# A change to a kernel

A Trainium2 kernel in Tile for eight cores. Each change is traced through the code before it is run; then its result is given, and at the end why.

## The inputs

From the reference program:

~~~python
D_MODEL = 2048
BATCH = 1
SEQ = 512
DEPTH = 1
CHUNK = 64
HEAD_DIM = 128
N_HEADS_SB = 8
N_HEADS_FOX = 8
W_SB = N_HEADS_SB * HEAD_DIM
W_FOX = N_HEADS_FOX * HEAD_DIM
MIX_WIDTH = W_SB + W_FOX
IN_COLS = 3 * W_SB + 3 * W_FOX + N_HEADS_FOX
D_FF = 4 * D_MODEL
Q_BLOCK = 128
EPS = 1e-6
kernel_name = "hybrid_stickbreaking_fox_block"
_drawn_inputs = setup_float32
def setup_float32(seed: int = 0) -> dict:
    key = jax.random.key(0)
    ks = jax.random.split(key, 12)
    f32 = jnp.float32
    x = jax.random.normal(ks[0], (BATCH, SEQ, D_MODEL), f32)
    g_attn = 1.0 + 0.05 * jax.random.normal(ks[1], (DEPTH, D_MODEL), f32)
    w_in = jax.random.normal(ks[2], (DEPTH, D_MODEL, IN_COLS), f32) * D_MODEL ** -0.5
    b_f = jax.random.uniform(ks[3], (DEPTH, N_HEADS_FOX), f32, 1.0, 4.0)
    g_out_sb = 1.0 + 0.05 * jax.random.normal(ks[4], (DEPTH, W_SB), f32)
    g_out_fox = 1.0 + 0.05 * jax.random.normal(ks[5], (DEPTH, W_FOX), f32)
    w_out = jax.random.normal(ks[6], (DEPTH, MIX_WIDTH, D_MODEL), f32) * MIX_WIDTH ** -0.5
    g_mlp = 1.0 + 0.05 * jax.random.normal(ks[7], (DEPTH, D_MODEL), f32)
    w_up = jax.random.normal(ks[8], (DEPTH, D_MODEL, D_FF), f32) * D_MODEL ** -0.5
    w_down = jax.random.normal(ks[9], (DEPTH, D_FF, D_MODEL), f32) * D_FF ** -0.5
    g_final = 1.0 + 0.05 * jax.random.normal(ks[10], (D_MODEL,), f32)
    return {"x": x, "g_attn": g_attn, "w_in": w_in, "b_f": b_f,
            "g_out_sb": g_out_sb, "g_out_fox": g_out_fox, "w_out": w_out,
            "g_mlp": g_mlp, "w_up": w_up, "w_down": w_down, "g_final": g_final}
def setup_float32(seed=0):
    import zlib
    import numpy as np
    out = dict(_drawn_inputs(seed))
    spreads = {}
    factors = {}
    for name, (base, spread) in spreads.items():
        noise = np.random.default_rng([zlib.crc32(name.encode()), seed]).standard_normal(out[name].shape)
        drawn = base * np.exp(spread * noise) if base else spread * noise
        out[name] = __import__('jax').numpy.asarray(drawn.astype(out[name].dtype))
    for name, factor in factors.items():
        out[name] = (out[name] * factor).astype(out[name].dtype)
    return out
def setup_inputs():
    return {k: jnp.asarray(v).astype(jnp.bfloat16) for k, v in setup_float32(0).items()}
~~~

## The kernel

This version passes the check below. Parts that the changes do not touch are left out, as marked.

~~~python
import numpy as np
from concourse import mybir, bass
BF = mybir.dt.bfloat16
F32 = mybir.dt.float32
ACT = mybir.ActivationFunctionType
OP = mybir.AluOpType
AX = mybir.AxisListType
EPS = 1e-6
SCALE = 128 ** -0.5
BIG = -1.0e30
SSP = 1
def input_shard_spec():
    a = ("core_a", "core_b", "hbm")
    return {"x": (None, None, a), "g_attn": (None, a), "w_up": (None, None, a), "w_down": (None, a, None)}
def kernel(tc, ins, outs):
    nc = tc.nc
    x, w_in, w_out = ins["x"], ins["w_in"], ins["w_out"]
    w_up, w_down = ins["w_up"], ins["w_down"]
    out = outs[0]
    G8 = [list(range(8))]
    sp_pid = nc.sync.partition_id()
    tab = np.zeros((128, 16), np.float32)
    for p in range(128):
        tab[p, p % 16] = 1.0
    tab_d = nc.inline_tensor(tab)
    from contextlib import ExitStack
    es = ExitStack()
    with es:
        cp = es.enter_context(tc.sbuf_pool(name="cp", bufs=1))
        wp = es.enter_context(tc.sbuf_pool(name="wp", bufs=1))
        rp = es.enter_context(tc.sbuf_pool(name="rp", bufs=1))
        sp = es.enter_context(tc.sbuf_pool(name="sp", bufs=2))
        pp = es.enter_context(tc.psum_pool(name="pp", bufs=1))
        def ps(shape, dt=F32):
            return pp.tile(shape, dt, tag="mm", name="mm", bufs=2)
        def pz(shape, dt=F32):
            return pp.tile(shape, dt, tag="pz", name="pz", bufs=4)
        def pt_(shape, dt=F32):
            return pp.tile(shape, dt, tag="pt", name="pt", bufs=2)
        nc.scalar.preload_act_table_set("natural_log_exp_and_others")
        es.enter_context(tc.manual_schedule(engines={mybir.EngineType.PE, mybir.EngineType.DVE, mybir.EngineType.Activation, mybir.EngineType.SP}))
        early = tc.sbuf_pool(name="early", bufs=1)
        ep = early.__enter__()
        xr = ep.tile([128, 4, 256], BF, name="xr")
        grow = cp.tile([34, 128], BF, name="grow")
        garow = cp.tile([2, 128], BF, name="garow")
        nc.scalar.dma_start(out=xr[:, 0:2, :], in_=x[0, 0:256, :].rearrange("(b t) d -> t b d", b=2))
        nc.scalar.dma_start(out=garow[:], in_=ins["g_attn"][0].rearrange("(k p) -> k p", p=128))
        nc.scalar.dma_start(out=xr[:, 2:4, :], in_=x[0, 256:512, :].rearrange("(b t) d -> t b d", b=2))
        nc.scalar.dma_start(out=grow[0:16, :], in_=ins["g_mlp"][0].rearrange("(k p) -> k p", p=128))
        nc.scalar.dma_start(out=grow[18:34, :], in_=ins["g_final"][:].rearrange("(k p) -> k p", p=128))
        sq = ep.tile([128, 4, 2, 128], BF, name="xsq")
        xg = ep.tile([128, 4, 2, 128], BF, name="xg")
        def load_w(dst, col, n=128, parts=1, sel=None):
            st = 16 // parts
            for a in range(0, 16, st) if sel is None else (sel * st,):
                nc.sync.dma_start(
                    out=dst[:, a:a + st, :],
                    in_=w_in[0, a * 128:(a + st) * 128, bass.ds(sp_pid * n + col, n)]
                    .rearrange("(k p) c -> p k c", p=128))
        wq_s = ep.tile([128, 16, 128], BF, name="wq_s")
        wk_s = ep.tile([128, 16, 128], BF, name="wk_s")
        wq_f = ep.tile([128, 16, 128], BF, name="wq_f")
        wk_f = ep.tile([128, 16, 128], BF, name="wk_f")
        wvf = ep.tile([128, 16, 129], BF, name="wvf")
        wvs = ep.tile([128, 16, 128], BF, name="wvs")
        load_w(wq_s[:], 0, parts=2, sel=0)
        load_w(wk_s[:], 1024, parts=2, sel=0)
        tabs = cp.tile([128, 16], F32, name="tabs")
        bfr = cp.tile([128, 1], BF, name="bfr")
        wo = wp.tile([128, 2, 2048], BF, name="wo")
        wu = [wp.tile([128, 16, 256], BF, name=f"wu{c}") for c in range(4)]
        def loads_2():
            load_w(wq_f[:], 3072, parts=2)
            load_w(wvf[:, :, 0:128], 5120)
            nc.sync.dma_start(out=grow[16:17, :], in_=ins["g_out_sb"][0:1, bass.ds(sp_pid * 128, 128)])
            nc.sync.dma_start(out=grow[17:18, :], in_=ins["g_out_fox"][0:1, bass.ds(sp_pid * 128, 128)])
            load_w(wvf[:, :, 128:129], 6144, 1)
            nc.sync.dma_start(out=bfr[:], in_=ins["b_f"][0, bass.ds(sp_pid, 1)].partition_broadcast(128))
            load_w(wk_f[:], 4096)
            load_w(wvs[:], 2048)
            nc.sync.dma_start(out=tabs[:], in_=tab_d[:])
            nc.sync.dma_start(out=wo[:, 0, :], in_=w_out[0, bass.ds(sp_pid * 128, 128), :])
            nc.sync.dma_start(out=wo[:, 1, :], in_=w_out[0, bass.ds(sp_pid * 128 + 1024, 128), :])
            for c in range(4):
                nc.sync.dma_start(out=wu[c][:], in_=w_up[0, :, c * 256:(c + 1) * 256].rearrange("(k p) c -> p k c", p=128))
        wz = cp.tile([128, 512], BF, name="wz")
        nc.vector.memset(wz[:], 0.0)
        g = nc.gpsimd
        ones = cp.tile([128, 128], BF, name="ones")
        g.memset(ones[:], 1.0)
        ident = cp.tile([128, 128], BF, name="ident")
        g.affine_select(out=ident[:], in_=ones[:], pattern=[[-1, 128]], compare_op=OP.is_equal,
                        fill=0.0, base=0, channel_multiplier=1)
        onesf = cp.tile([128, 128], F32, name="onesf")
        g.memset(onesf[:], 1.0)
        identf = cp.tile([128, 128], F32, name="identf")
        g.affine_select(out=identf[:], in_=onesf[:], pattern=[[-1, 128]], compare_op=OP.is_equal,
                        fill=0.0, base=0, channel_multiplier=1)
        epsb = cp.tile([128, 1], F32, name="epsb")
        g.memset(epsb[:], EPS)
        bf32 = cp.tile([128, 1], F32, name="bf32")
        esel = cp.tile([128, 16], BF, name="esel")
        def warm(n, w=512):
            if n:
                p = pt_([128, 512])
                for _ in range(n):
                    nc.tensor.matmul(p[:, 0:w], lhsT=wz[:, 0:128], rhs=wz[:, 0:w], start=True, stop=True)
        warm(5)
        gT = cp.tile([128, 2], F32, name="gT")
# ... lines 111 to 113 left out
        hh = [rp.tile([128, 2, 8, 16, 16], BF, name=f"hh{h}") for h in range(2)]
        xrT = cp.tile([128, 16, 64], BF, name="xrT")
        xraw = ep.tile([128, 8, 2, 4, 16], BF, name="xraw")
        hx = ep.tile([128, 4, 16, 128], BF, name="hx")
        ssr = ep.tile([SSP, 512], BF, name="ssr")
        ssg = ep.tile([8 * SSP, 512], BF, name="ssg")
        rB = ep.tile([128, 512], F32, name="rB")
        rC = cp.tile([128, 4], F32, name="rC")
        def hT(k, b0, b1):
            return hx[:, b0, k] if b1 == b0 + 1 else hx[:, b0:b1, k]
        def gather_x(cc):
            ps4 = []
            def gather(b):
                view = hx[:, b].rearrange("p (r a) t -> p r (a t)", r=8)
                inc = cc.remote_dma_broadcast_einops(view, xg[:, b].rearrange("p a t -> p (a t)"),
                                                     remote_sem=cc.sems[8 + b], repeat="R p f -> S p R f")
                cc.wait_inc(cc.sems[8 + b], inc, acquire=[view])
            for b in range(4):
                p = pz([128, 2, 128])
# ... lines 133 to 148 left out
            inc = cc.remote_dma_broadcast_einops(ssg[:], ssr[:], remote_sem=cc.sems[12], repeat="R p f -> S (R p) f")
            cc.wait_inc(cc.sems[12], inc, acquire=[ssg[:]])
            gather(2)
            gather(3)
# ... lines 153 to 160 left out
        def token_scales():
            p = pz([128, 512])
            nc.tensor.matmul(p[:], lhsT=ones[0:8 * SSP, :], rhs=ssg[:], start=True, stop=True)
            pc = pt_([128, 4])
            for b in range(4):
                nc.tensor.matmul(pc[:, b:b + 1], lhsT=ssg[:, b * 128:(b + 1) * 128], rhs=ones[0:8 * SSP, 0:1],
                                 start=(b == 0), stop=True, skip_group_check=True)
            for src, dst in ((p, rB), (pc, rC)):
                nc.scalar.activation(dst[:], src[:], ACT.Ln, bias=epsb[:], scale=1.0 / (2048 * SSP))
                nc.scalar.activation(dst[:], dst[:], ACT.Exp, scale=-0.5)
        def residual(cc):
            nc.scalar.copy(xraw[0:1, 0, 0, 0, 0:1], xraw[0:1, 0, 0, 0, 0:1])
            view = xrT[:].rearrange("p (r a) c -> p r (a c)", r=8)
            inc = cc.remote_dma_broadcast_einops(view, xraw[:].rearrange("p s a b t -> p s (a b t)"),
                                                 remote_sem=cc.sems[13], rearrange="R p S f -> S p R f")
            cc.wait_inc(cc.sems[13], inc, acquire=[view])
        gT2 = cp.tile([128, 34], F32, name="gT2")
        def gains2():
            gp2 = pt_([128, 64], BF)
            nc.tensor.transpose(gp2[:, 0:34], grow[:, :], ident[0:34, 0:34])
            nc.vector.tensor_copy(gT2[:], gp2[:, 0:34])
        qs = cp.tile([128, 512], BF, name="qs")
        ks = cp.tile([128, 512], BF, name="ks")
        qf = cp.tile([128, 512], BF, name="qf")
        kf = cp.tile([128, 512], BF, name="kf")
        vs = [cp.tile([128, 128], BF, name=f"vs{i}") for i in range(4)]
        vf = [cp.tile([128, 128], BF, name=f"vf{i}") for i in range(4)]
        fl = [cp.tile([128, 2], F32, name=f"fl{h}") for h in range(2)]
        def qkv_pair():
            pq, pk = ps([128, 512]), ps([128, 512])
            def part(p, w, k0, k1, b0, b1):
                for k in range(k0, k1):
                    nc.tensor.matmul(p[:, b0 * 128:b1 * 128], lhsT=w[:, k, :], rhs=hT(k, b0, b1),
                                     start=(k == 0 and b0 == 0), stop=True, skip_group_check=True)
# ... lines 195 to 203 left out
            nc.vector.tensor_tensor(out=ks[:], in0=pk[:], in1=rB[:], op=OP.mult)
        def qkv_qf(hook):
            p = ps([128, 512])
            for k in range(16):
                nc.tensor.matmul(p[:], lhsT=wq_f[:, k, :], rhs=hT(k, 0, 4), start=(k == 0), stop=(k == 15))
                if k == 7:
                    hook()
            yield
            nc.vector.scalar_tensor_tensor(out=qf[:], in0=p[:], scalar=SCALE, in1=rB[:], op0=OP.mult, op1=OP.mult)
        def qkv_kf(h):
            p = ps([128, 256])
            w = slice(h * 256, (h + 1) * 256)
            for k in range(16):
                nc.tensor.matmul(p[:], lhsT=wk_f[:, k, :], rhs=hT(k, 2 * h, 2 * h + 2), start=(k == 0), stop=(k == 15))
            yield
            nc.vector.tensor_tensor(out=kf[:, w], in0=p[:], in1=rB[:, w], op=OP.mult)
        def qkv_v(i, fox_side, act=False, bank=ps, hook=None):
            h, b = i // 2, i % 2
            n = 129 if fox_side else 128
# ... lines 223 to 237 left out
        crow = [cp.tile([128, 128], BF, name=f"crow{h}") for h in range(2)]
        chls = [cp.tile([128, 128], BF, name=f"chl{h}") for h in range(2)]
        for h in range(2):
            g.memset(chls[h][:], 0.0)
        def gates(h):
            ab = sp.tile([128, 2], F32, tag="g_ab", name="g_ab")
            nc.scalar.activation(ab[:], fl[h][:], ACT.Abs)
            e = sp.tile([128, 2], F32, tag="g_e", name="g_e")
            nc.scalar.activation(e[:], ab[:], ACT.Exp, scale=-1.0)
            l = sp.tile([128, 2], F32, tag="g_l", name="g_l")
            nc.scalar.activation(l[:], e[:], ACT.Ln, bias=1.0)
            yield
            lf = sp.tile([128, 2], F32, tag="g_lf", name="g_lf")
            nc.vector.scalar_tensor_tensor(out=lf[:], in0=fl[h][:], scalar=0.0, in1=l[:], op0=OP.min, op1=OP.subtract)
            hib = cp.tile([128, 2], BF, name=f"lfh{h}")
            nc.vector.tensor_copy(hib[:], lf[:])
            lob = cp.tile([128, 2], BF, name=f"lfl{h}")
# ... lines 255 to 271 left out
        mixT = cp.tile([128, 4, 2, 128], BF, name="mixT")
        def head_out(h, head, o, rs, bs=(0, 1)):
            n = len(bs)
            ss = sp.tile([128, n], F32, tag="hss", name="hss", bufs=4)
            for m, b in enumerate(bs):
                junk = sp.tile([128, 128], BF, tag="hj", name="hj")
                nc.scalar.activation(junk[:], o[:, m, :], ACT.Square, accum_out=ss[:, m:m + 1],
                                     **({} if rs is None else {"scale": rs[:, b:b + 1]}))
            lnv = sp.tile([128, n], F32, tag="hln", name="hln", bufs=4)
            nc.scalar.activation(lnv[:], ss[:], ACT.Ln, bias=epsb[:], scale=1.0 / 128)
            r = sp.tile([128, n], F32, tag="hr", name="hr", bufs=4)
            nc.scalar.activation(r[:], lnv[:], ACT.Exp, scale=-0.5)
            yield
            on = sp.tile([128, n, 128], BF, tag="on", name="on", bufs=4)
# ... lines 286 to 303 left out
        def sb(h):
# ... lines 305 to 320 left out
            def chain(jp):
                ab = sp.tile([128, 2, 256], F32, tag="ab", name="ab")
                nc.scalar.activation(ab[:], zp[jp][:], ACT.Abs)
                nc.scalar.activation(ab[:], ab[:], ACT.Exp, scale=-1.0)
                nc.scalar.activation(ab[:], ab[:], ACT.Ln, bias=1.0)
                abt[jp] = ab
            def split(jp):
                s = sp.tile([128, 2, 256], F32, tag="spl", name="spl")
                nc.vector.scalar_tensor_tensor(out=s[:], in0=zp[jp][:], scalar=0.0, in1=abt[jp][:], op0=OP.max, op1=OP.add)
                th = sp.tile([128, 2, 256], BF, tag="sphi", name="sphi", bufs=3)
                nc.vector.tensor_copy(th[:], s[:])
                tl = sp.tile([128, 2, 256], BF, tag="splo", name="splo", bufs=3)
                nc.vector.tensor_tensor(out=tl[:], in0=s[:], in1=th[:], op=OP.subtract)
                hi[jp] = th
                lo[jp] = tl
# ... lines 336 to 343 left out
            for jp in reversed(range(n2)):
# ... lines 345 to 356 left out
                a = sp.tile([128, 2, 256], BF, tag="aT", name="aT", bufs=3)
# ... lines 358 to 373 left out
        def fox(h):
            nm = sp.tile([128, 2], F32, tag="nm", name="nm")
            p = sp.tile([128, 2, 512], BF, tag="pf", name="pf")
            s = sp.tile([128, 2], F32, tag="psm", name="psm")
# ... lines 378 to 409 left out
            pT = sp.tile([128, 7, 128], BF, tag="pT", name="pT")
            for m0, m1 in ((0, 3), (3, 7)) if h else ((0, n),):
                nc.vector.tensor_copy(pT[:, m0:m1, :], tp[:, m0:m1, :])
            rs = sp.tile([128, 2], F32, tag="prs", name="prs")
# ... lines 414 to 416 left out
            for bs in groups:
# ... lines 418 to 425 left out
                if bs == (0,):
                    yield
        def fin_gen(gn):
            for _ in gn:
                pass
        rcv = [rp.tile([128, 2048], BF, name=f"rcv{b}") for b in range(4)]
        wT = [cp.tile([128, 16, 16], F32, name=f"wT{b}") for b in range(4)]
        ev2 = [cp.tile([128, 1], F32, name=f"ev2_{b}") for b in range(4)]
        def a2a(cc, sem, dst, src):
            inc = cc.remote_dma_broadcast_einops(dst[:], src[:], remote_sem=sem, rearrange="R (S t) f -> S (R t) f")
            cc.wait_inc(sem, inc, acquire=[dst[:]])
        def outproj(i, hook=None, act=(0, 2)):
            pt = sp.tile([128, 2048], BF, tag="part", name="part", bufs=2)
# ... lines 439 to 449 left out
            return pt
        def a2a_t(cc, sem, dst, src):
            inc = cc.remote_dma_broadcast_einops(dst[:].rearrange("p (r f) -> p r f", r=8), src, remote_sem=sem,
                                                 rearrange="R p S f -> S p R f")
            cc.wait_inc(sem, inc, acquire=[dst[:]])
        def rsum(dst, src, halves=2):
            d = dst[:].rearrange("p k t -> p (k t)")
            v = src[:].rearrange("p (r f) -> p f r", r=8)
            n = 256 // halves
            for a in range(halves):
                w = slice(a * n, (a + 1) * n)
                nc.vector.tensor_reduce(out=d[:, w], in_=v[:, w, :], axis=AX.X, op=OP.add)
        def outproj_t(cc, i, hook=None, act=(0, 2)):
            pt = sp.tile([128, 2048], BF, tag="part", name="part", bufs=2)
            pv = pt[:].rearrange("p (s k t) -> p s k t", s=8, k=16)
            for c in range(4):
                p = (ps, pz)[c % 2]([128, 4, 128])
                for k in range(4):
                    kk = c * 4 + k
                    for hd in range(2):
                        nc.tensor.matmul(p[:, k, :], lhsT=wo[:, hd, kk * 128:(kk + 1) * 128], rhs=mixT[:, i, hd, :],
                                         start=(k == 0 and hd == 0), stop=True, skip_group_check=True)
                o, src = pv[:, :, c * 4:c * 4 + 4, :], p[:].rearrange("p k (s t) -> p s k t", s=8)
                if c in act:
                    nc.scalar.activation(o, src, ACT.Copy)
                else:
                    nc.vector.tensor_copy(o, src)
                if hook is not None and c in hook:
                    hook[c]()
            a2a_t(cc, cc.sems[i], rcv[i], pt[:].rearrange("p (s f) -> p s f", s=8))
        def send(cc, i, pt):
            a2a(cc, cc.sems[i], rcv[i], pt)
        w3 = []
        def colsum(sq):
            part = sp.tile([128, 16], BF, tag="cs", name="cs")
            with nc.allow_low_precision(reason="16 squares per partial, 128 partials summed in f32"):
                nc.vector.tensor_reduce(out=part[:], in_=sq[:].rearrange("p k t -> p t k"), axis=AX.X, op=OP.add)
            return part
        def pick(gs):
            jk = sp.tile([128, 16], F32, tag="pj", name="pj")
            t = sp.tile([128, 1], F32, tag="pk", name="pk")
            nc.vector.tensor_tensor_reduce(out=jk[:], in0=gs, in1=tmask[:], scale=1.0, scalar=0.0, op0=OP.mult,
                                           op1=OP.add, accum_out=t[:])
            return t
        def bk(t):
            return t.unsqueeze(1).to_broadcast([128, 16, 16])
        def bt(t):
            return t.unsqueeze(2).to_broadcast([128, 16, 16])
        def mid(cc, i):
            h, b = i // 2, i % 2
            x1 = wT[i]
            if i < 2:
                y = pz([128, 16, 16])
                for k in range(16):
                    nc.tensor.matmul(y[:, k, :], lhsT=rcv[i][:, k * 128:(k + 1) * 128], rhs=esel[:],
                                     start=(k == 0), stop=True, skip_group_check=True)
            else:
                y = x1
                rsum(y, rcv[i])
            nc.vector.tensor_tensor(out=wT[i][:], in0=y[:], in1=xrT[:, :, i * 16:(i + 1) * 16], op=OP.add)
            xs = sp.tile([128, 16, 16], BF, tag="xs", name="xs")
            nc.vector.tensor_tensor(out=xs[:], in0=x1[:], in1=bt(gT2[:, 0:16]), op=OP.mult)
            inc = cc.remote_dma_broadcast_einops(hh[h][:, b].rearrange("p r k t -> p r (k t)"),
                                                 xs[:].rearrange("p k t -> p (k t)"),
                                                 remote_sem=cc.sems[4 + i], repeat="R p f -> S p R f")
            cc.wait_inc(cc.sems[4 + i], inc, acquire=[hh[h][:, b].rearrange("p r k t -> p r (k t)")])
            yield
            sq = sp.tile([128, 16, 16], F32, tag="sqf", name="sqf")
            nc.scalar.activation(sq[:], x1[:], ACT.Square)
            yield
            cs = colsum(sq)
            yield
            gs = pt_([128, 16])
            nc.tensor.matmul(gs[:], lhsT=ones[:], rhs=cs[:], start=True, stop=True)
            v = sp.tile([128, 16], F32, tag="v2", name="v2")
            nc.vector.tensor_scalar(out=v[:], in0=gs[:], scalar1=1.0 / 2048, scalar2=EPS, op0=OP.mult, op1=OP.add)
            nc.vector.tensor_tensor(out=wT[i][:], in0=x1[:], in1=bk(v[:]), op=OP.mult)
            vp = pick(v[:])
            nc.vector.scalar_tensor_tensor(out=ev2[i][:], in0=vp[:], scalar=EPS, in1=vp[:], op0=OP.mult, op1=OP.mult)
            if i == 3:
                for t in range(2):
                    w3.append(lp.tile([128, 16, 16], BF, name=f"w3_{t}"))
                nc.vector.tensor_copy(w3[0][:], wT[3][:])
                nc.vector.tensor_tensor(out=w3[1][:], in0=wT[3][:], in1=w3[0][:], op=OP.subtract)
        def up(h, u):
            for f in range(8):
                p = ps([128, 256])
                for k in range(16):
                    nc.tensor.matmul(p[:], lhsT=wu[f // 2][:, k, (f % 2) * 128:(f % 2 + 1) * 128],
                                     rhs=hh[h][:, :, :, k, :], start=(k == 0), stop=(k == 15))
                r = sp.tile([128, 256], BF, tag="ur", name="ur", bufs=3)
                nc.scalar.activation(r[:], p[:], ACT.Relu)
                t = lp.tile([128, 256], BF, tag="u", name="u", bufs=12)
                nc.vector.tensor_tensor(out=t[:], in0=r[:], in1=r[:], op=OP.mult)
                u.append(t)
                yield
        def down(cc, i, u, rcv2):
            b = i % 2
            pt = sp.tile([128, 2048], BF, tag="part", name="part", bufs=2)
            for c in range(4):
                p = ps([128, 512])
                for f in range(8):
                    nc.tensor.matmul(p[:], lhsT=u[f][:, b * 128:(b + 1) * 128], rhs=wd[c][:, f, :],
                                     start=(f == 0), stop=(f == 7))
                if c % 2 == 0:
                    nc.scalar.activation(pt[:, c * 512:(c + 1) * 512], p[:], ACT.Copy)
                else:
                    nc.vector.tensor_copy(pt[:, c * 512:(c + 1) * 512], p[:])
            a2a(cc, cc.sems[i], rcv2[i], pt)
        def down_t(cc, u, rcv2):
            pt = lp.tile([128, 2, 8, 16, 16], BF, name="part2")
            pv = pt[:].rearrange("p b s k t -> p k (b s) t")
            for c in range(8):
                p = ps([128, 2, 256])
                for k in range(2):
                    kk = c * 2 + k
                    for f in range(8):
                        nc.tensor.matmul(p[:, k, :], lhsT=wd[kk // 4][:, f, (kk % 4) * 128:(kk % 4 + 1) * 128], rhs=u[f][:],
                                         start=(k == 0 and f == 0), stop=(f == 7), skip_group_check=True)
                o, src = pv[:, c * 2:c * 2 + 2], p[:].rearrange("p k (q t) -> p k q t", t=16)
                if c % 2 == 0:
                    nc.scalar.activation(o, src, ACT.Copy)
                else:
                    nc.vector.tensor_copy(o, src)
            for b in range(2):
                a2a_t(cc, cc.sems[b], rcv2[b], pt[:, b].rearrange("p s k t -> p s (k t)"))
        def down_last(cc, i, u, rcv2, hook):
            b = i % 2
            pt = sp.tile([128, 2048], BF, tag="part", name="part", bufs=2)
            def a2a_part(lo, hi, sem):
                inc = cc.remote_dma_broadcast_einops(rcv2[i][:, lo:hi], pt[:, lo:hi], remote_sem=sem,
                                                     rearrange="R (S t) f -> S (R t) f")
                cc.wait_inc(sem, inc, acquire=[rcv2[i][:, lo:hi]])
            for c in range(9):
                lo, n = (c * 256, 256) if c < 7 else (1792 + (c - 7) * 128, 128)
                p = ps([128, n])
                w = slice(lo, lo + n)
                for f in range(8):
                    nc.tensor.matmul(p[:], lhsT=u[f][:, b * 128:(b + 1) * 128],
                                     rhs=wd[lo // 512][:, f, lo % 512:lo % 512 + n],
                                     start=(f == 0), stop=(f == 7))
                    if f == 3 and c + 0.5 in hook:
                        hook[c + 0.5]()
                if c in (1, 3, 5, 8):
                    nc.scalar.activation(pt[:, w], p[:], ACT.Copy)
                else:
                    nc.vector.tensor_copy(pt[:, w], p[:])
                if c == 3:
                    a2a_part(0, 1024, cc.sems[8])
                if c == 6:
                    a2a_part(1024, 1792, cc.sems[9])
                if c == 8:
                    a2a_part(1792, 2048, cc.sems[i])
                    nc.scalar.copy(fin[2][0:1, 0, 0:1], fin[2][0:1, 0, 0:1])
                    out_dma(nc.sync, 2, fin)
                if c in hook:
                    hook[c]()
        def out_dma(eng, i, fin, a=0, b=128):
            eng.dma_start(
                out=out[0, i * 128:(i + 1) * 128, :].rearrange("(r t) (c d) -> t c r d", r=8, c=8)[a // 8:b // 8],
                in_=fin[i][a:b])
        def final(cc, i, rcv2, fin, ks=((0, 16),)):
            single = len(ks) == 1
            sq = sp.tile([128, 16, 16], F32, tag="sqf", name="sqf")
            sg = lp.tile([128, 2, 16, 8], BF, tag="sg", name="sg", bufs=2)
            sgv = sg[:].rearrange("p a t c -> p c a t")
            dsum = i < 2
            yk = ks if single else ks + ks[-1:]
            ys = [] if dsum else [pz([128, k1 - k0, 16]) for k0, k1 in yk]
            if single:
                src = [lp.tile([128, 16, 16], F32, tag="xo", name="xo", bufs=2)]
            else:
                src = ys
                for (k0, k1), y in zip(yk, ys):
                    for t in range(2):
                        nc.tensor.matmul(y[:], lhsT=ident[:], rhs=w3[t][:, k0:k1], start=(t == 0), stop=True,
                                         skip_group_check=True)
                yield
            gs = None if single else pt_([128, 16])
            if not single:
                sqb = lp.tile([128, 16, 16], BF, tag="sqb", name="sqb", bufs=1)
                sql = lp.tile([128, 2, 16, 8], BF, tag="sql", name="sql", bufs=1)
                bias = lp.tile([128, 1], F32, tag="fbias", name="fbias", bufs=1)
            for n, (k0, k1) in enumerate(ks):
                if dsum:
                    y = src[0]
                    rsum(y, rcv2[i])
                else:
                    y = ys[n]
                for k in () if dsum else range(k0, k1):
                    nc.tensor.matmul(y[:, k - k0, :], lhsT=rcv2[i][:, k * 128:(k + 1) * 128], rhs=esel[:],
                                     start=(k == 0 and single), stop=True, skip_group_check=True)
                if not single and k1 == 16:
                    for k in range(k0, k1):
                        nc.tensor.matmul(ys[-1][:, k - k0, :], lhsT=rcv2[i][:, k * 128:(k + 1) * 128], rhs=esel[:],
                                         start=False, stop=True, skip_group_check=True)
                w = slice(k0, k1)
                if single:
                    nc.vector.tensor_tensor(out=src[0][:], in0=y[:], in1=wT[i][:], op=OP.add)
                elif k1 < 16:
                    nc.scalar.activation(sqb[:, w], y[:], ACT.Square)
                else:
                    nc.scalar.activation(sql[:], y[:].unsqueeze(3).to_broadcast([128, k1 - k0, 16, 8]), ACT.Square)
                nc.vector.tensor_tensor(out=sgv[:, k0 // 2:k1 // 2], in0=src[n if single or k1 < 16 else -1][:].rearrange("p (c a) t -> p c a t", a=2),
                                        in1=gT2[:, 18 + k0:18 + k1].rearrange("p (c a) -> p c a", a=2).unsqueeze(3)
                                        .to_broadcast([128, (k1 - k0) // 2, 2, 16]), op=OP.mult)
                if not single and n == 1:
                    for k in range(k1):
                        nc.tensor.matmul(gs[:], lhsT=ones[:], rhs=sqb[:, k, :], start=(k == 0), stop=(k == k1 - 1))
                    ms = pick(gs[:])
                    nc.vector.scalar_tensor_tensor(out=bias[:], in0=ms[:], scalar=1.0 / 2048, in1=ev2[i][:],
                                                   op0=OP.mult, op1=OP.add)
                if not single and k1 == 16:
                    gl = pt_([128, 1])
                    for k in range(2):
                        nc.tensor.matmul(gl[:], lhsT=sql[:, k].rearrange("p t c -> p (t c)"), rhs=ones[:, 0:1],
# ... lines 666 to 668 left out
            if single:
                yield
                nc.scalar.activation(sq[:], src[0][:], ACT.Square)
                cs = colsum(sq)
                yield
# ... lines 674 to 677 left out
            r = sp.tile([128, 1], F32, tag="rstd", name="rstd", bufs=4)
            if single:
                lnv = sp.tile([128, 1], F32, tag="lnv", name="lnv", bufs=4)
# ... lines 681 to 684 left out
            fo = sp.tile([128, 2, 128], BF, tag="fo", name="fo")
# ... lines 686 to 691 left out
            for n, (a, b) in enumerate(pieces):
                sem = cc.sems[4 + i] if n == 0 else cc.sems[9 + n]
                inc = cc.remote_dma_broadcast_einops(fin[i][a:b], fo[a:b].rearrange("p a d -> p (a d)"),
                                                     remote_sem=sem, repeat="R p f -> S p R f")
                cc.wait_inc(sem, inc, acquire=[fin[i][a:b]])
                if i != 2:
                    out_dma(nc.sync, i, fin, a, b)
        with tc.collective(replica_groups=G8, shared_outs=[t[:] for t in rcv] + [t[:] for t in hh] + [hx[:], ssg[:], xrT[:]], sems=14) as cc:
            gather_x(cc)
            zer = cp.tile([128, 512], BF, name="zer")
            g.memset(zer[:], 0.0)
            nones = cp.tile([128, 128], BF, name="nones")
            g.memset(nones[:], -1.0)
            ntx = cp.tile([128, 128], BF, name="ntx")
            g.affine_select(out=ntx[:], in_=nones[:], pattern=[[1, 128]], compare_op=OP.is_ge,
                            fill=0.0, base=0, channel_multiplier=-1)
            mq = cp.tile([128, 128], BF, name="mq")
            g.affine_select(out=mq[:], in_=zer[:, 0:128], pattern=[[-1, 128]], compare_op=OP.is_ge,
                            fill=BIG, base=0, channel_multiplier=1)
            negm = cp.tile([128, 2, 256], BF, name="negm")
            g.affine_select(out=negm[:], in_=zer[:].rearrange("p (a b) -> p a b", a=2), pattern=[[-128, 2], [1, 256]],
                            compare_op=OP.is_gt, fill=BIG, base=0, channel_multiplier=-1)
            ntri = cp.tile([128, 128], BF, name="ntri")
            g.affine_select(out=ntri[:], in_=nones[:], pattern=[[-1, 128]], compare_op=OP.is_ge,
                            fill=0.0, base=0, channel_multiplier=1)
            rsel = cp.tile([128, 2, 128], BF, name="rsel")
# ... lines 718 to 722 left out
            tmask = cp.tile([128, 16], F32, name="tmask")
# ... lines 724 to 732 left out
            qkv_pair()
            q0 = qkv_qf(lambda: (next(s0), next(s1)))
            next(q0)
            next(s0)
            fin_gen(q0)
            residual(cc)
            gains2()
            nc.scalar.copy(bf32[:], bfr[:])
            qkv_v(0, 1)
            qkv_v(1, 1, bank=pt_)
            next(ga)
            next(s1)
# ... lines 745 to 749 left out
            next(ga)
            fin_gen(k0)
            next(s1)
            qkv_v(2, 1, hook=lambda: fin_gen(ga))
            next(f0)
            next(f0)
            qkv_v(3, 1)
            next(s1)
            next(gb)
            next(gb)
            qkv_v(0, 0, True)
            next(f0)
            qkv_v(1, 0)
            next(gb)
            next(f0)
            next(s0)
            k1 = qkv_kf(1)
            next(k1)
            next(f0)
            next(s0)
            fin_gen(k1)
            fin_gen(gb)
            next(s1)
            nc.scalar.copy(esel[:], tabs[:])
            fin_gen(f0)
            fin_gen(s0)
            next(f1)
            next(f1)
            p0 = outproj(0, act=(2, 3))
            send(cc, 0, p0)
            qkv_v(2, 0)
            next(f1)
            next(s1)
            p1 = outproj(1, {0: lambda: next(f1), 1: lambda: next(s1), 2: lambda: next(f1)}, (0, 2, 3))
            send(cc, 1, p1)
            qkv_v(3, 0, True)
            next(s1)
            next(f1)
            next(f1)
            next(m0)
            next(s1)
            outproj_t(cc, 2, act=(0, 1, 2, 3), hook={0: lambda: (next(f1), next(s1)), 1: lambda: (next(m1), fin_gen(f1), fin_gen(s1))})
            next(m0)
            outproj_t(cc, 3)
            next(m0)
            next(m1)
            next(m1)
            early.__exit__(None, None, None)
            lp = es.enter_context(tc.sbuf_pool(name="lp", bufs=1))
            wd = [lp.tile([128, 8, 512], BF, name=f"wd{c}") for c in range(4)]
            fin = [lp.tile([128, 8, 256], BF, name=f"fin{b}") for b in range(4)]
            u0 = []
            g0 = up(0, u0)
            next(m2)
            next(g0)
            for c in range(4):
                nc.vector.tensor_copy(wd[c][0:1, 0, 0:1], ident[0:1, 0:1])
            for c in range(4):
                nc.sync.dma_start(out=wd[c][:], in_=w_down[0, :, c * 512:(c + 1) * 512].rearrange("(k p) c -> p k c", p=128))
            next(m2)
            next(g0)
            fin_gen(m0)
            fin_gen(m1)
            next(m2)
            next(m3)
            next(g0)
            next(g0)
            fin_gen(m2)
            next(m3)
            next(g0)
            next(m3)
            next(g0)
            next(g0)
            fin_gen(m3)
            fin_gen(g0)
        rcv2 = rcv
        with tc.collective(replica_groups=G8, shared_outs=[t[:] for t in rcv2] + [t[:] for t in fin], sems=13) as cc:
            down_t(cc, u0, rcv2)
            u1 = []
            g1 = up(1, u1)
            e0, e1, e2 = [final(cc, i, rcv2, fin) for i in range(3)]
            e3 = final(cc, 3, rcv2, fin, ((0, 8), (8, 14), (14, 16)))
            next(g1)
            next(e0)
            next(g1)
            next(g1)
            next(e0)
            next(g1)
            next(e0)
            next(e1)
            next(g1)
            fin_gen(e0)
            next(g1)
            next(e1)
            next(g1)
            next(e1)
            fin_gen(g1)
            fin_gen(e1)
            down(cc, 2, u1, rcv2)
            down_last(cc, 3, u1, rcv2, {2: lambda: (next(e2), next(e2)), 4.5: lambda: next(e2), 4: lambda: (fin_gen(e2), nc.scalar.preload_act_table_set("abs_reciprocal_sqrt_and_small"))})
            next(e3)
            next(e3)
            next(e3)
            next(e3)
            fin_gen(e3)
~~~

## The check

Each version is built for the chip and then run in the instruction-level simulator with its race detector on. The run must end, and the outputs must be finite and agree with the reference within bounds. A version can fail by a data race, a semaphore race, a deadlock, NaN or inf, wrong values, a read of memory that it has not written, or a refusal by the build. The simulator fills memory that was never written with NaN and refuses most reads of bytes that still belong to an earlier tile. Tile gives a tile its slot at its first write; tiles of one tag take their slots in the order in which the code first writes them, while other ready work may be reordered; a deadlock over slots is found when the kernel is built. The race detector takes semaphore waits and drains, with what follows from them, as order. Queue order serves between TensorE's matmuls and transposes, except in the row-tile case below; on another engine it does not order a compute instruction's write after an earlier compute instruction's read, whatever the distance. It also counts as data races, when nothing orders them, two engines on one PSUM bank and 32-partition quadrant, reads included; two matmuls from different row tiles of one tiling mode into one bank and quadrant; and two Pool instructions in which different Q7 cores both read or both write the same 16 partitions, the cores being counted from each operand's start partition. A wait on an engine's compute instruction covers its earlier compute instructions. Most reads of SBUF or PSUM bytes last written under another tensor's name are refused, padding included.

## Change 1, to the kernel above

~~~diff
--- before.py
+++ after.py
@@ -11,7 +11,7 @@
 SSP = 1
 def input_shard_spec():
     a = ("core_a", "core_b", "hbm")
-    return {"x": (None, None, a), "g_attn": (None, a), "w_up": (None, None, a), "w_down": (None, a, None)}
+    return {"x": (None, None, a), "g_attn": (None, a), "w_up": (None, None, a)}
 def kernel(tc, ins, outs):
     nc = tc.nc
     x, w_in, w_out = ins["x"], ins["w_in"], ins["w_out"]
@@ -527,10 +527,14 @@
             vp = pick(v[:])
             nc.vector.scalar_tensor_tensor(out=ev2[i][:], in0=vp[:], scalar=EPS, in1=vp[:], op0=OP.mult, op1=OP.mult)
             if i == 3:
-                for t in range(2):
-                    w3.append(lp.tile([128, 16, 16], BF, name=f"w3_{t}"))
-                nc.vector.tensor_copy(w3[0][:], wT[3][:])
-                nc.vector.tensor_tensor(out=w3[1][:], in0=wT[3][:], in1=w3[0][:], op=OP.subtract)
+                pv = pay.rearrange("p s q t -> p q s t")
+                w = [wT[3][:].rearrange("p (s a) t -> p a s t", a=2), pv[:, 0:2], pv[:, 2:4]]
+                for a in range(2):
+                    nc.vector.tensor_copy(w[1][:, a], w[0][:, a])
+                    nc.vector.tensor_tensor(out=w[2][:, a], in0=w[0][:, a], in1=w[1][:, a], op=OP.subtract)
+                vb = v[:].unsqueeze(1).to_broadcast([128, 8, 16])
+                nc.vector.tensor_copy(pv[:, 4], vb)
+                nc.vector.tensor_tensor(out=pv[:, 5], in0=vb, in1=pv[:, 4], op=OP.subtract)
         def up(h, u):
             for f in range(8):
                 p = ps([128, 256])
@@ -540,7 +544,16 @@
                 r = sp.tile([128, 256], BF, tag="ur", name="ur", bufs=3)
                 nc.scalar.activation(r[:], p[:], ACT.Relu)
                 t = lp.tile([128, 256], BF, tag="u", name="u", bufs=12)
-                nc.vector.tensor_tensor(out=t[:], in0=r[:], in1=r[:], op=OP.mult)
+                if h == 0:
+                    nc.vector.tensor_tensor(out=t[:], in0=r[:], in1=r[:], op=OP.mult)
+                else:
+                    nc.vector.tensor_tensor(out=t[:, 0:128], in0=r[:, 0:128], in1=r[:, 0:128], op=OP.mult)
+                    nc.vector.tensor_tensor(out=ub[:, f, :], in0=r[:, 128:256], in1=r[:, 128:256], op=OP.mult)
+                    if f % 2:
+                        c = f // 2
+                        nc.sync.dma_start(
+                            out=wu[c][:], in_=w_down[0, c * 2048:(c + 1) * 2048, bass.ds(sp_pid * 256, 256)]
+                            .rearrange("(k p) c -> p k c", p=128))
                 u.append(t)
                 yield
         def down(cc, i, u, rcv2):
@@ -557,7 +570,7 @@
                     nc.vector.tensor_copy(pt[:, c * 512:(c + 1) * 512], p[:])
             a2a(cc, cc.sems[i], rcv2[i], pt)
         def down_t(cc, u, rcv2):
-            pt = lp.tile([128, 2, 8, 16, 16], BF, name="part2")
+            pt = part2
             pv = pt[:].rearrange("p b s k t -> p k (b s) t")
             for c in range(8):
                 p = ps([128, 2, 256])
@@ -573,37 +586,75 @@
                     nc.vector.tensor_copy(o, src)
             for b in range(2):
                 a2a_t(cc, cc.sems[b], rcv2[b], pt[:, b].rearrange("p s k t -> p s (k t)"))
-        def down_last(cc, i, u, rcv2, hook):
-            b = i % 2
-            pt = sp.tile([128, 2048], BF, tag="part", name="part", bufs=2)
-            def a2a_part(lo, hi, sem):
-                inc = cc.remote_dma_broadcast_einops(rcv2[i][:, lo:hi], pt[:, lo:hi], remote_sem=sem,
-                                                     rearrange="R (S t) f -> S (R t) f")
-                cc.wait_inc(sem, inc, acquire=[rcv2[i][:, lo:hi]])
-            for c in range(9):
-                lo, n = (c * 256, 256) if c < 7 else (1792 + (c - 7) * 128, 128)
-                p = ps([128, n])
-                w = slice(lo, lo + n)
-                for f in range(8):
-                    nc.tensor.matmul(p[:], lhsT=u[f][:, b * 128:(b + 1) * 128],
-                                     rhs=wd[lo // 512][:, f, lo % 512:lo % 512 + n],
-                                     start=(f == 0), stop=(f == 7))
-                    if f == 3 and c + 0.5 in hook:
-                        hook[c + 0.5]()
-                if c in (1, 3, 5, 8):
-                    nc.scalar.activation(pt[:, w], p[:], ACT.Copy)
-                else:
-                    nc.vector.tensor_copy(pt[:, w], p[:])
-                if c == 3:
-                    a2a_part(0, 1024, cc.sems[8])
-                if c == 6:
-                    a2a_part(1024, 1792, cc.sems[9])
-                if c == 8:
-                    a2a_part(1792, 2048, cc.sems[i])
+        def gather_u(cc):
+            seen = lp.tile([1, 2], BF, name="seen")
+            for (dst, f0, f1), sem in zip(ug, (8, 9, 14)):
+                if f0 == 4:
+                    for b in range(2):
+                        nc.vector.tensor_copy(seen[:, b:b + 1], fin[b][0:1, 0, 0:1])
+                    cells = ub[0:1, 4:8, :].rearrange("o (a f) t -> o a f t", a=2)[:, :, 1, 127:128]
+                    nc.vector.tensor_copy(cells, cells)
+                inc = cc.remote_dma_broadcast_einops(dst, ub[:, f0:f1, :].rearrange("p f t -> p (f t)"),
+                                                     remote_sem=cc.sems[sem], repeat="R p f -> S p R f")
+                cc.wait_inc(cc.sems[sem], inc, acquire=[dst])
+        def residual3(cc):
+            inc = cc.remote_dma_broadcast_einops(pr[:].rearrange("p r q t -> p r (q t)"),
+                                                 pay.rearrange("p s q t -> p s (q t)"),
+                                                 remote_sem=cc.sems[13], rearrange="R p S f -> S p R f")
+            cc.wait_inc(cc.sems[13], inc, acquire=[pr[:]])
+        def residual3_in():
+            nc.vector.tensor_copy(prc[:].rearrange("p q (r t) -> p q r t", r=8), pr[:].rearrange("p r q t -> p q r t"))
+            p = pt_([128, 1])
+            for t in range(2):
+                nc.tensor.matmul(p[:], lhsT=prc[:, 4 + t, :], rhs=ident[:, 0:1], start=(t == 0), stop=(t == 1))
+            vt = lp.tile([128, 1], F32, name="vt")
+            nc.vector.tensor_copy(vt[:], p[:])
+            nc.vector.scalar_tensor_tensor(out=ev3[:], in0=vt[:], scalar=EPS, in1=vt[:], op0=OP.mult, op1=OP.mult)
+        def down_last(cc, hook):
+            ss = lp.tile([128, 2], F32, name="ss")
+            junk = lp.tile([128, 128], BF, name="ssj")
+            fo = [lp.tile([128, 128], BF, name=f"fo3_{a}") for a in range(2)]
+            n = 0
+            for a in range(2):
+                w = slice(a * 128, (a + 1) * 128)
+                p = pz([128, 128])
+                for t in range(2):
+                    nc.tensor.matmul(p[:], lhsT=prc[:, 2 * t + a, :], rhs=ident[:], start=(t == 0), stop=False)
+                for src, f0, f1 in ug:
+                    for r in range(8):
+                        for f in range(f0, f1):
+                            kk = r * 8 + f
+                            nc.tensor.matmul(p[:], lhsT=src[:, r, (f - f0) * 128:(f - f0 + 1) * 128],
+                                             rhs=wu[kk // 16][:, kk % 16, w], start=False, stop=(kk == 63))
+                            n += 1
+                            if n in hook:
+                                hook[n]()
+                nc.scalar.activation(junk[:], p[:], ACT.Square, accum_out=ss[:, a:a + 1])
+                if a:
                     nc.scalar.copy(fin[2][0:1, 0, 0:1], fin[2][0:1, 0, 0:1])
                     out_dma(nc.sync, 2, fin)
-                if c in hook:
-                    hook[c]()
+                    inc = cc.remote_dma_broadcast_einops(ssq[:], ss[:], remote_sem=cc.sems[12], repeat="R p f -> S p R f")
+                    cc.wait_inc(cc.sems[12], inc, acquire=[ssq[:]])
+                nc.vector.tensor_tensor(out=fo[a][:], in0=p[:], in1=gfb[:, w], op=OP.mult)
+                inc = cc.remote_dma_broadcast_einops(fin[3][:, :, w], fo[a][:], remote_sem=cc.sems[10 + a],
+                                                     repeat="R p f -> S p R f")
+                cc.wait_inc(cc.sems[10 + a], inc, acquire=[fin[3][:, :, w]])
+            tot = lp.tile([128, 1], F32, name="ss_tot")
+            nc.vector.tensor_reduce(out=tot[:], in_=ssq[:].rearrange("p r a -> p (r a)"), axis=AX.X, op=OP.add)
+            rt = lp.tile([128, 1], F32, name="ss_r")
+            nc.scalar.activation(rt[:], tot[:], ACT.Abs_reciprocal_sqrt, bias=ev3[:], scale=1.0 / 2048)
+            def scale(act, r0, r1, a):
+                o = fin[3][:, r0:r1, a * 128:(a + 1) * 128]
+                if act:
+                    nc.scalar.activation(o, o, ACT.Copy, scale=rt[:])
+                else:
+                    nc.vector.tensor_scalar(out=o, in0=o, scalar1=rt[:], scalar2=None, op0=OP.mult)
+            scale(False, 0, 4, 0)
+            scale(True, 4, 8, 0)
+            for q in (0, 2, 1, 3):
+                scale(q > 1, 2 * q, 2 * q + 2, 1)
+                nc.sync.dma_start(out=out[0, 384:512, q * 512:(q + 1) * 512],
+                                  in_=fin[3][:, 2 * q:2 * q + 2, :].rearrange("p r d -> p (r d)"))
         def out_dma(eng, i, fin, a=0, b=128):
             eng.dma_start(
                 out=out[0, i * 128:(i + 1) * 128, :].rearrange("(r t) (c d) -> t c r d", r=8, c=8)[a // 8:b // 8],
@@ -798,6 +849,16 @@
             lp = es.enter_context(tc.sbuf_pool(name="lp", bufs=1))
             wd = [lp.tile([128, 8, 512], BF, name=f"wd{c}") for c in range(4)]
             fin = [lp.tile([128, 8, 256], BF, name=f"fin{b}") for b in range(4)]
+            part2 = lp.tile([128, 2, 8, 16, 16], BF, name="part2")
+            ub = lp.tile([128, 8, 128], BF, name="ub")
+            pay = ub[:].rearrange("p f t -> p (f t)")[:, 0:768].rearrange("p (s q t) -> p s q t", s=8, q=6)
+            pr = lp.tile([128, 8, 6, 16], BF, name="pr")
+            prc = lp.tile([128, 6, 128], BF, name="prc")
+            gfb = lp.tile([128, 256], BF, name="gfb")
+            ssq = lp.tile([128, 8, 2], F32, name="ssq")
+            ev3 = lp.tile([128, 1], F32, name="ev3")
+            ug = [(hh[0][:].rearrange("p a s k t -> p (a s k t)").rearrange("p (r f) -> p r f", r=8), 0, 4)]
+            ug += [(rcv[b][:].rearrange("p (r f) -> p r f", r=8), 4 + 2 * b, 6 + 2 * b) for b in range(2)]
             u0 = []
             g0 = up(0, u0)
             next(m2)
@@ -805,7 +866,8 @@
             for c in range(4):
                 nc.vector.tensor_copy(wd[c][0:1, 0, 0:1], ident[0:1, 0:1])
             for c in range(4):
-                nc.sync.dma_start(out=wd[c][:], in_=w_down[0, :, c * 512:(c + 1) * 512].rearrange("(k p) c -> p k c", p=128))
+                nc.sync.dma_start(out=wd[c][:], in_=w_down[0, bass.ds(sp_pid * 1024, 1024), c * 512:(c + 1) * 512].rearrange("(k p) c -> p k c", p=128))
+            nc.sync.dma_start(out=gfb[:], in_=ins["g_final"][bass.ds(sp_pid * 256, 256)].partition_broadcast(128))
             next(m2)
             next(g0)
             fin_gen(m0)
@@ -823,12 +885,12 @@
             fin_gen(m3)
             fin_gen(g0)
         rcv2 = rcv
-        with tc.collective(replica_groups=G8, shared_outs=[t[:] for t in rcv2] + [t[:] for t in fin], sems=13) as cc:
+        with tc.collective(replica_groups=G8, shared_outs=[t[:] for t in rcv2] + [t[:] for t in fin] + [hh[0][:], pr[:], ssq[:]], sems=15) as cc:
+            residual3(cc)
             down_t(cc, u0, rcv2)
             u1 = []
             g1 = up(1, u1)
             e0, e1, e2 = [final(cc, i, rcv2, fin) for i in range(3)]
-            e3 = final(cc, 3, rcv2, fin, ((0, 8), (8, 14), (14, 16)))
             next(g1)
             next(e0)
             next(g1)
@@ -845,10 +907,8 @@
             next(e1)
             fin_gen(g1)
             fin_gen(e1)
+            gather_u(cc)
             down(cc, 2, u1, rcv2)
-            down_last(cc, 3, u1, rcv2, {2: lambda: (next(e2), next(e2)), 4.5: lambda: next(e2), 4: lambda: (fin_gen(e2), nc.scalar.preload_act_table_set("abs_reciprocal_sqrt_and_small"))})
-            next(e3)
-            next(e3)
-            next(e3)
-            next(e3)
-            fin_gen(e3)
+            residual3_in()
+            down_last(cc, {50: lambda: next(e2), 58: lambda: next(e2), 72: lambda: next(e2),
+                           84: lambda: (fin_gen(e2), nc.scalar.preload_act_table_set("abs_reciprocal_sqrt_and_small"))})
~~~

### Trace

1. The hunks in order.
 - `input_shard_spec`: `w_down` loses its shard, so each core sees [1, 8192, 2048].
 - `mid`, i == 3: `w3` is replaced by writes into `pay`, a view of `ub`.
 - `up`, h == 1: squares go to `t[:, 0:128]` and `ub[:, f, :]`; on odd f a DMA refills `wu[f//2]` from `w_down`.
 - `down_t`: `part2` is allocated earlier.
 - New: `gather_u` (sems 8, 9, 14; destinations `hh[0]`, `rcv[0]`, `rcv[1]`), `residual3` (sem 13), `residual3_in` (one `pt` bank) and a rewritten `down_last` (two `pz` tiles, sems 10, 11, 12).
 - Setup: new `lp` tiles, `wd` rows taken by `sp_pid`, `gfb` load.
 - Second collective: three more shared outs, `sems=15`; `e3` is gone.

2. Does `w_down[0, bass.ds(sp_pid * 1024, 1024), ...]` match this core's `w_up` shard? In the passing kernel `gather_x` places rank r's shard of x at chunks 2r, 2r+1 of `hx`, which multiply unsharded `w_in` rows. So shard position equals rank r. Rows r*1024.. are then the right ones, provided `partition_id` is the rank in `list(range(8))`, which is the numbering of that group. The `wu` refill has rows c*2048.. = 16*128, shape [128, 16, 256]: it fits.

3. `pay` is 768 of the 1024 elements of `ub`: s=8, q=6, t=16. For a=0,1, `w[0][:, a]` is k = 2s+a of `wT[3]`; high parts go to q=0,1, low parts to q=2,3, v to q=4,5. All 768 elements are written before `residual3` sends them. `pay` is a closure name bound after `early.__exit__`; the i == 3 tail runs only in `fin_gen(m3)`, later. Defined in time.

4. Can `up(1)` spoil `pay` in flight? `ub[:, 0, :]` at f=0 writes bytes that the send of `residual3` reads, and both go through `ub`, so the write waits for the send. That send needs only the peers' readiness at collective entry, which depends on nothing after it. No cycle.

5. `residual3` maps [p, S, 96] to `pr` [p, R, 96]; `prc[:, q, r*16+t]` is then natural token order. `prc[:, 2t+a, :]` as lhsT with `ident` gives token by column, q = a and 2+a: high plus low, correct. `prc[:, 4+t, :]` with `ident[:, 0:1]` picks partition 0's v, the same on all partitions since `gs` came from an all-ones matmul. `ev3` = v*v*EPS, as `ev2`.

6. `wu[c]` refill: up(1) reads `wu[f // 2]`; f=0,1 use `wu[0]`, refilled after f=1; f=6,7 use `wu[3]`, refilled after f=7. `yield` and the DMA come after the matmuls in code, so the write waits for the reads. Earlier readers (up(0)) are older on TensorE. `down` uses `u[f][:, 0:128]` with b=0, exactly the half of `t` written when h == 1; the unwritten half is never read, and `down_t` reads only the full `u0` tiles.

7. Does `gather_u` overwrite a peer's `rcv[0]` while the peer still sums it in `final(0)`? `rcv2 = rcv`, and the entry handshake precedes `down_t`'s own arrivals, so it cannot cover this. Guard: at f0 == 4, `seen[:, b:b+1]` copies `fin[b][0:1, 0, 0:1]` for b=0,1, then `cells` is rewritten, then the send. The `fin[b]` read stands behind `cc.wait_inc(sem, inc, acquire=[fin[i][a:b]])`, a count over all eight senders. A peer sends `fo` only after values derived from `rsum(y, rcv2[i])`, through `sgv`. Part of the making of `fo` is left out, but its data can only come from there.

8. Do both sends depend on the rewritten cells? `ub[0:1, 4:8, :]` with a=2 and inner index 1 gives f=5 and f=7, column 127. The second send reads f 4:6, the third f 6:8; each contains one cell. The sends wait for the VectorE copy, and by the check's rule that wait covers the earlier `seen` copies. The first send goes into `hh[0]`, last read by up(0), which `fin_gen(g0)` ends before the second collective, and `hh[0][:]` is in its `shared_outs`. Closed.

9. Deadlock through `seen`: VectorE stalls until all peers send `fin[0]` and `fin[1]`; those sends come from `fin_gen(e0)` and `fin_gen(e1)`, before `gather_u` on every core. `out_dma` and the `wu` loads on SP wait only for the same earlier events. No cycle.

10. `down_last` numbers: `hh[0]` is 4096 elements, 8*512; `rcv[b]` 2048, 8*256. First trip r=0, f=0: kk=0, `wu[0][:, 0, w]`. Middle, `ug[1]`, r=3, f=4: kk=28, `wu[1][:, 12, w]`. Last, r=7, f=7: kk=63, stop. n runs 64 per half, so hooks at 50 (a=0), 58, 72 and 84 all fire. `e2` gets three `next` and a `fin_gen`, as in the old hooks. Token rows are (r t), natural, and rank r's columns land in `fin[3][:, r, :]`, so output columns q*512 match.

11. Semaphores: 0–2 for exchanges, 4–6 for finals, 8, 9, 14, 10, 11, 12, 13; all below 15 and each used once. `final` for i<3 might use 10 or 11 if `pieces` had several entries; that line is left out, and the split belonged naturally to the multi-part `e3`.

12. PSUM: `pz` has 4 slots; two `down_last` tiles and one of `e2`. ScalarE Square, then VectorE `p*gfb`, read one tile; same-bank accesses of two engines are serialized within a tensor. The accumulation opens with `start=(t == 0)`; hook matmuls go to other banks. ScalarE Square on PSUM and VectorE with one PSUM input are legal.

13. Space in bytes: `wp` 40960, `rp` 32768, printed `cp` about 22900, printed `sp` about 42900, new `lp` about 73200 (wd 32768, fin 16384, part2 8192, u 6144, ub 2048, pr and prc 3072, xo and sg 3072, the rest about 1500). The sum is about 212700 against 208 KiB = 212992, the usable size by the Trainium skill's SBUF page, which gives it as approximate. Growth is about 4.5 KiB. Tiles in left-out lines could cross this; the printed ones do not.

14. The tail: `ssq` is summed over 16 values, `rt` uses scale 1/2048 and bias `ev3`. `scale` covers r 0:4 and 4:8 for a=0, then each q pair for a=1, and each DMA follows both. `fin[2]` is touched by ScalarE before its DMA, after `fin_gen(e2)` at 84. Values follow the old formula with one more bf16 rounding.

15. The riskiest new access is the remote overwrite of `rcv[0]` and `rcv[1]`; the `seen` and `cells` copies close it. No certain fault was found; the remaining doubt is the tight SBUF total. The forecast is a pass.

Verdict before the run: it passes the check (chance of passing: 73 in 100).

### Result

The version passed the check.

## Why change 1 passed

A near version failed with a data race:

~~~text
concourse.bass_interp.WorkerRaceCondition: Worker process crashed during simulation: 1 (exit code 1), 3 (exit code 1), 5 (exit code 1), 6 (exit code 1), 7 (exit code 1), 8 (exit code 1)
Worker 1 raised bass_rust.RaceCondition: Multi-core race on part2_1107: prior op issued by core 0, current op issued by core 4 (detected on core 0)
[cut]
~~~

From that version to this one (the hunks that bear on the fault; one other is left out):

~~~diff
--- before.py
+++ after.py
@@ -588,8 +588,14 @@
                 a2a_t(cc, cc.sems[b], rcv2[b], pt[:, b].rearrange("p s k t -> p s (k t)"))
         def gather_u(cc):
-            for j in range(2):
-                inc = cc.remote_dma_broadcast_einops(ug[j], ub[:, j * 4:(j + 1) * 4, :].rearrange("p f t -> p (f t)"),
-                                                     remote_sem=cc.sems[8 + j], repeat="R p f -> S p R f")
-                cc.wait_inc(cc.sems[8 + j], inc, acquire=[ug[j]])
+            seen = lp.tile([1, 2], BF, name="seen")
+            for (dst, f0, f1), sem in zip(ug, (8, 9, 14)):
+                if f0 == 4:
+                    for b in range(2):
+                        nc.vector.tensor_copy(seen[:, b:b + 1], fin[b][0:1, 0, 0:1])
+                    cells = ub[0:1, 4:8, :].rearrange("o (a f) t -> o a f t", a=2)[:, :, 1, 127:128]
+                    nc.vector.tensor_copy(cells, cells)
+                inc = cc.remote_dma_broadcast_einops(dst, ub[:, f0:f1, :].rearrange("p f t -> p (f t)"),
+                                                     remote_sem=cc.sems[sem], repeat="R p f -> S p R f")
+                cc.wait_inc(cc.sems[sem], inc, acquire=[dst])
         def residual3(cc):
             inc = cc.remote_dma_broadcast_einops(pr[:].rearrange("p r q t -> p r (q t)"),
@@ -852,5 +858,6 @@
             ssq = lp.tile([128, 8, 2], F32, name="ssq")
             ev3 = lp.tile([128, 1], F32, name="ev3")
-            ug = [t[:].rearrange("p a s k t -> p (a s k t)").rearrange("p (r f) -> p r f", r=8) for t in (hh[0], part2)]
+            ug = [(hh[0][:].rearrange("p a s k t -> p (a s k t)").rearrange("p (r f) -> p r f", r=8), 0, 4)]
+            ug += [(rcv[b][:].rearrange("p (r f) -> p r f", r=8), 4 + 2 * b, 6 + 2 * b) for b in range(2)]
             u0 = []
             g0 = up(0, u0)
@@ -879,5 +886,5 @@
             fin_gen(g0)
         rcv2 = rcv
-        with tc.collective(replica_groups=G8, shared_outs=[t[:] for t in rcv2] + [t[:] for t in fin] + [hh[0][:], part2[:], pr[:], ssq[:]], sems=14) as cc:
+        with tc.collective(replica_groups=G8, shared_outs=[t[:] for t in rcv2] + [t[:] for t in fin] + [hh[0][:], pr[:], ssq[:]], sems=15) as cc:
             residual3(cc)
             down_t(cc, u0, rcv2)
~~~

The place most likely to break is the second use, inside one collective, of buffers that peers write remotely. `gather_u` pushes `ub` into every core's `rcv[0]` and `rcv[1]` after those tiles took the `down_t` exchange and were read by `rsum(y, rcv2[i])`. The collective's entry cannot cover a read made after it, so a sender needs proof that all eight receivers have finished reading.

The `seen` copies give it. They read `fin[0]` and `fin[1]`, which wait for the full count from all eight senders under `acquire=[fin[i][a:b]]`; a peer's `fo` is computed from its summed `rcv`. The `cells` copy then rewrites one element in each of the second and third send's source, on the same engine as `seen`, so both sends follow it.

The near version sent its second half into `part2` instead, with no such copy. `part2` is the source that each core's own `a2a_t` sends in `down_t`; a fast peer could overwrite it before that core's send had read it. The message fits: "Multi-core race on part2_1107", prior op by core 0, current op by core 4. It does not name the pair; the prior op is likely core 0's send to another receiver. Core 4 writes `ub` for f 4 to 7 after its `rsum` of `rcv[0]` and `rcv[1]` on VectorE, and those reads wait for core 0's slices, so core 0's copies into `part2` and its sends to core 4 come before the push; its sends to the other cores do not. The rule is that `wait_inc`, as used here, executes nothing itself: this core's later accesses to the buffers in `acquire=` wait for the count, and inside one collective it holds back no peer's push.

On a chip. No chip run of this version is shown, and a pass in the simulator leaves that open.

The trace in hindsight. The forecast was right. Steps 7 and 8 decided it: the remote overwrite of `rcv` and the `seen` and `cells` dependence. Step 12 stands: for i = 2, `dsum` is false and `yk` has one entry, so `e2` takes one `pz` tile, and live tiles never share a bank. Step 14 is false in "one more bf16 rounding": on the printed lines the old path rounds in `sg` and `fo` and the new one in `fo` and `fin[3]`, two each, while the bf16 partial sums that the old `down_last` sent in `pt` are gone. No other number recounted differs: 64 per half, kk 0, 28 and 63, 4096 and 2048 elements, 768 of 1024. Steps 7 and 11 rested partly on left-out lines of `final` (`fo`, `pieces`). The run settles those, and the space doubt of step 13.

To carry over. When a remote push reuses, within one collective, a buffer that the receiver still reads or sends from, look for a dependence through data from every receiver that was made after that use, and check that each send's source bytes depend on it.
